# A change to a kernel

A Trainium2 kernel in raw Bass. Each change is traced through the code before it is run; then its result is given, and at the end why.

## The inputs

From the reference program:

~~~python
D_MODEL = 1024
BATCH = 1
SEQ = 128
DEPTH = 2
DEC_BATCH = 1
DEC_SEQ = 256
PAST_LEN = 128
GRID_W = 64
N_MIXERS = 2
N_HEADS = 16
N_KV_HEADS = 4
HEAD_DIM = D_MODEL // N_HEADS
Q_PER_KV = N_HEADS // N_KV_HEADS
ROPE_THETA = 10000.0
Q_BLOCK = 128
POOL_WINDOWS = (2, 4, 8, 16)
N_POOL_GROUPS = len(POOL_WINDOWS)
POOL_GROUP_DIM = D_MODEL // N_POOL_GROUPS
N_EXPERT_GROUPS = 4
EXPERTS_PER_GROUP = 8
N_EXPERTS = N_EXPERT_GROUPS * EXPERTS_PER_GROUP
TOP_K_IN_GROUP = 2
D_EXPERT = D_MODEL // 4
N_ATTN_LAYERS = (DEPTH + N_MIXERS - 1) // N_MIXERS
N_POOL_LAYERS = DEPTH // N_MIXERS
N_MOD = 6
EPS = 1e-6
kernel_name = "hybrid_diffusion_gqa_pool_hmoe_step"
F32 = jnp.float32
_drawn_inputs = setup_inputs
def setup_inputs(seed: int = 0) -> dict:
    key = jax.random.key(seed)
    ks = jax.random.split(key, 24)
    def nrm(k, shape, s):
        return jax.random.normal(k, shape, F32) * s
    dq = (N_HEADS + 2 * N_KV_HEADS) * HEAD_DIM
    return {
        "x_prompt": nrm(ks[0], (BATCH, SEQ, D_MODEL), 1.0),
        "x_sample": nrm(ks[1], (DEC_BATCH, DEC_SEQ, D_MODEL), 1.0),
        "c": nrm(ks[2], (DEC_BATCH, D_MODEL), 1.0),
        "cache_k": nrm(ks[3], (DEC_BATCH, N_ATTN_LAYERS, PAST_LEN, N_KV_HEADS, HEAD_DIM), 1.0),
        "cache_v": nrm(ks[4], (DEC_BATCH, N_ATTN_LAYERS, PAST_LEN, N_KV_HEADS, HEAD_DIM), 1.0),
        "c_ctx": nrm(ks[5], (D_MODEL,), 1.0),
        "norm_mix_g": 1.0 + nrm(ks[6], (DEPTH, D_MODEL), 0.02),
        "norm_ffn_g": 1.0 + nrm(ks[7], (DEPTH, D_MODEL), 0.02),
        "ada_w": nrm(ks[8], (DEPTH, D_MODEL, N_MOD * D_MODEL), D_MODEL ** -0.5),
        "ada_b": nrm(ks[9], (DEPTH, N_MOD * D_MODEL), 0.02),
        "attn_w_qkv": nrm(ks[10], (N_ATTN_LAYERS, D_MODEL, dq), D_MODEL ** -0.5),
        "attn_q_norm": 1.0 + nrm(ks[11], (N_ATTN_LAYERS, HEAD_DIM), 0.02),
        "attn_k_norm": 1.0 + nrm(ks[12], (N_ATTN_LAYERS, HEAD_DIM), 0.02),
        "attn_w_o": nrm(ks[13], (N_ATTN_LAYERS, N_HEADS * HEAD_DIM, D_MODEL), (N_HEADS * HEAD_DIM) ** -0.5),
        "pool_w": nrm(ks[14], (N_POOL_LAYERS, N_POOL_GROUPS, POOL_GROUP_DIM, POOL_GROUP_DIM), POOL_GROUP_DIM ** -0.5),
        "pool_scale": 1.0 + nrm(ks[15], (N_POOL_LAYERS, D_MODEL), 0.1),
        "moe_w_group": nrm(ks[16], (DEPTH, D_MODEL, N_EXPERT_GROUPS), D_MODEL ** -0.5),
        "moe_w_expert": nrm(ks[17], (DEPTH, N_EXPERT_GROUPS, D_MODEL, EXPERTS_PER_GROUP), D_MODEL ** -0.5),
        "moe_w_gate": nrm(ks[18], (DEPTH, N_EXPERTS, D_MODEL, D_EXPERT), D_MODEL ** -0.5),
        "moe_w_up": nrm(ks[19], (DEPTH, N_EXPERTS, D_MODEL, D_EXPERT), D_MODEL ** -0.5),
        "moe_w_down": nrm(ks[20], (DEPTH, N_EXPERTS, D_EXPERT, D_MODEL), D_EXPERT ** -0.5),
    }
def setup_inputs(seed=0):
    import zlib
    import numpy as np
    out = dict(_drawn_inputs(seed))
    spreads = {}
    factors = {'attn_q_norm': 3.36}
    for name, (base, spread) in spreads.items():
        noise = np.random.default_rng([zlib.crc32(name.encode()), seed]).standard_normal(out[name].shape)
        drawn = base * np.exp(spread * noise) if base else spread * noise
        out[name] = __import__('jax').numpy.asarray(drawn.astype(out[name].dtype))
    for name, factor in factors.items():
        out[name] = (out[name] * factor).astype(out[name].dtype)
    return out
~~~

## The kernel

This version passes the check below. Parts that the changes do not touch are left out, as marked.

~~~python
from contextlib import ExitStack
import numpy as np
import concourse.bass as bass
from concourse import mybir
F32 = mybir.dt.float32
U32 = mybir.dt.uint32
ALU = mybir.AluOpType
ACT = mybir.ActivationFunctionType
AX = mybir.AxisListType
P = 128
D = 1024
KD = D // P
NTOK = 384
TT = NTOK // P
CTX = 128
# ... lines 16 to 20 left out
FE = 256
EPS = 1e-6
SCALE = HD ** -0.5
TC = 64
EXTRA = (2 * NTOK - 1) // TC
NS = NE + 1
TWICE = 25
NT = NS + EXTRA
RING = 4
SLOTS = RING + 2
NBUF = 4
ACH = 512
NCH = 6 * D // ACH
NONE = 4096.0
NMOD = 6 * KD
CONDS = ((0, 0, CTX), (1, CTX, NTOK))
# ... lines 37 to 39 left out
                  ("half", 1), ("place", P), ("tiles", NT), ("rev", NE), ("revg", NG), ("extra", EXTRA), ("full", NTOK // TC - 1),
# ... lines 41 to 48 left out
def constants():
# ... lines 50 to 65 left out
    first = TC * (place + (place > TWICE))
# ... lines 67 to 101 left out
    def __init__(self, eng, sem, n=0):
        self.eng, self.sem, self.n = eng, sem, n
# ... lines 104 to 107 left out
def build(nc, x_prompt, x_sample, c, cache_k, cache_v, c_ctx, norm_mix_g, norm_ffn_g, ada_w, ada_b,
# ... lines 109 to 111 left out
    with ExitStack() as ctx:
        def sb(name, shape, dt=F32):
            return ctx.enter_context(nc.sbuf_tensor(name, shape, dt))
        def sem(name):
            return ctx.enter_context(nc.semaphore(name))
# ... lines 117 to 119 left out
        hT = sb("hT", [P, KD, NTOK])
# ... lines 121 to 126 left out
        gains = sb("gains", [P, 56])
        bias = sb("bias", [P, 2, NMOD])
        condT = sb("condT", [P, KD, 62])
        adas = sb("adas", [P, 4, ACH])
        mods = sb("mods", [P, 2, NMOD, 2])
# ... lines 132 to 134 left out
        ss = sb("ss", [P, 64])
# ... lines 136 to 150 left out
        low = ring[:, 0:2, :].rearrange("p a b -> p (a b)")
        wqkv = [low[:, n * KD * 512:(n + 1) * KD * 512].rearrange("p (k n) -> p k n", k=KD) for n in range(3)]
# ... lines 153 to 162 left out
        ada_place = [high[:, KD * D:], adaw[:, 0].rearrange("p k n -> p (k n)"), adaw[:, 1].rearrange("p k n -> p (k n)"),
# ... lines 164 to 166 left out
        ADA_AT = [TAIL, LEFT, RIGHT, HIGH0, HIGH1] + [(i + 2) % 3 for i in range(5, 2 * NCH - 3)] + [RING3, RING0, RING1]
        ADA_SIGNAL = [at if at < RING3 else at - RING3 for at in ADA_AT]
# ... lines 169 to 182 left out
        BAND_AT = {1: (0, SPAN), 2: (4 * SPAN, SPAN), 0: (8 * SPAN, CTX)}
        def band(t, g):
            first, n = BAND_AT[t]
            return bands[:, first + g * n:first + (g + 1) * n]
# ... lines 187 to 189 left out
        parts = [free[:, 2048:4096], cc[:, 3328:5376], cc[:, 5376:7424]]
        parts = [part.rearrange("p (k d) -> p k d", k=2) for part in parts]
# ... lines 192 to 199 stand in the diff
        more_down = [flat_h[:, 2 * D:3 * D], adas[:, 0:2, :].rearrange("p a n -> p (a n)")]
        IN_X = KD * NTOK // (2 * FE)
        sixth_gu = [xT[:, :, :].rearrange("p k t -> p (k t)"), adas[:, 2:4, :].rearrange("p a n -> p (a n)")]
# ... lines 203 to 208 left out
        bank = [ctx.enter_context(nc.psum_tensor(f"bank{i}", [P, 512], F32)) for i in range(3)]
        pairs = [ctx.enter_context(nc.psum_tensor(f"bank{i}", [P, 2, 512], F32)) for i in (3, 5)]
        bank += [pair[:, i, :] for pair in pairs for i in range(2)]
# ... lines 212 to 218 stand in the diff
        ada_mm, ada_copied, ada_vec, mods_ready = map(sem, ("ada_mm", "ada_copied", "ada_vec", "mods_ready"))
        ss_ready, std_x, dgx_ready = sem("ss_ready"), sem("std_x"), sem("dgx_ready")
        xt_mm, xt_copied, hn_mm, hn_copied, h_ready = map(sem, ("xt_mm", "xt_copied", "hn_mm", "hn_copied", "h_ready"))
        qkv_mm, qkv_copied, qkv_sq, qk_ms, qk_std, qkv_done = map(sem, (
            "qkv_mm", "qkv_copied", "qkv_sq", "qk_ms", "qk_std", "qkv_done"))
        qk_summed = sem("qk_summed")
        qk_mm, qk_copied, k_mm, k_copied = map(sem, ("qk_mm", "qk_copied", "k_mm", "k_copied"))
        sc_mm, sc_max, sc_exp, sc_normed = map(sem, ("sc_mm", "sc_max", "sc_exp", "sc_normed"))
        pt_mm, pt_copied, pt3_mm, pt3_copied, pv_mm, o_copied = map(sem, (
            "pt_mm", "pt_copied", "pt3_mm", "pt3_copied", "pv_mm", "o_copied"))
        side_mm, side_copied = sem("side_mm"), sem("side_copied")
        mix_mm = {n: sem(f"mix_mm{n}") for n in (0, 2)}
        x_new = {n: sem(f"x_new{n}") for n in (0, 2)}
        sq_ready, st_mm, std_ready, root_ready, xr_ready, h_new, h_ctx = map(sem, (
            "sq_ready", "st_mm", "std_ready", "root_ready", "xr_ready", "h_new", "h_ctx"))
        df_mm, df_even, df_odd, band_ready = map(sem, ("df_mm", "df_even", "df_odd", "band_ready"))
        lgT_mm, lgT_copied = sem("lgT_mm"), sem("lgT_copied")
        lg_mm, lg_read, gexp, apart, texp, picked = map(sem, ("lg_mm", "lg_read", "gexp", "apart", "texp", "picked"))
        cnt_mm, over_ready, over_mm, slots_ready = map(sem, ("cnt_mm", "over_ready", "over_mm", "slots_ready"))
        hb_mm, hb_copied, tab_mm, idx_ready, xg_clear = map(sem, (
            "hb_mm", "hb_copied", "tab_mm", "idx_ready", "xg_clear"))
        s_rowsout = sem("s_rowsout")
        s_win = [sem(f"s_win{b}") for b in range(SLOTS)]
        s_wout = [sem(f"s_wout{b}") for b in range(SLOTS)]
        s_last_half = sem("s_last_half")
# ... lines 244 to 248 left out
        s_xg = [sem(f"s_xg{b}") for b in range(NBUF)]
        s_y = [sem(f"s_y{b}") for b in range(NBUF)]
        xs_w, xs_g, xs_y, x_idx, x_products, x_moved, x_silu, x_down = (
            [sem(f"{n}{l}") for l in range(2)] for n in (
# ... lines 253 to 268 left out
        xg_mm, xgT_ready, gu_mm, silu_ready, hid_ready, hid_mm, hidT_ready, down_mm, y_ready = map(sem, (
            "xg_mm", "xgT_ready", "gu_mm", "silu_ready", "hid_ready", "hid_mm", "hidT_ready", "down_mm", "y_ready"))
        s_xin = [[sem(f"s_xin{t}{k}") for k in range(2)] for t in range(TT)]
        std_t = sem("std_t")
        results_in, extras_over, gates_mm, y_order = map(sem, ("results_in", "extras_over", "gates_mm", "y_order"))
        x1_mm, x1_copied, gates_read, x_sum = map(sem, ("x1_mm", "x1_copied", "gates_read", "x_sum"))
# ... lines 275 to 283 left out
        MODS_STEP = 4
# ... lines 285 to 290 stand in the diff
        POOL_ORDER = tuple(range(KD))
# ... lines 292 to 296 left out
        def mod(l, i, k, cond):
            return mods[:, l, i * KD + k, cond:cond + 1]
        block = ctx.enter_context(nc.Block())
        @block.sync
        def _(sp):
# ... lines 302 to 308 stand in the diff
                    sp.dma_start(ring[:, b, 0:2 * KD * FE], w).then_inc(arrived, 16)
                elif b == RING:
                    sp.dma_start(more_gu, w).then_inc(arrived, 16)
                else:
                    sp.dma_start(sixth_gu[0], w[:, 0:IN_X * 2 * FE]).then_inc(arrived, 16)
                    sp.dma_start(sixth_gu[1], w[:, IN_X * 2 * FE:KD * 2 * FE]).then_inc(arrived, 16)
            def load_out(l, e, b, arrived, halves=(0, 1)):
                w = moe_w_out[l, bass.ds(e, 1)].rearrange("o p n -> (o p) n")
                if b < RING:
                    sp.dma_start(ring[:, b, 2 * KD * FE:], w).then_inc(arrived, 16)
                elif b == RING:
                    for j in halves:
                        sp.dma_start(more_down[j], w[:, j * D:(j + 1) * D]).then_inc(arrived, 16)
                else:
                    sp.dma_start(sixth_down, w).then_inc(arrived, 16)
            def load_expert(l, b):
                load_in(l, b, b, s_win[b])
                load_out(l, b, b, s_wout[b])
# ... lines 327 to 341 stand in the diff
            for i in range(8, 2 * NCH - 3):
                load_ada(i)
            for l in range(2):
                if l == 0:
# ... lines 346 to 351 left out
                        load_expert(l, b)
# ... lines 353 to 359 stand in the diff
                    for b in (2, 3):
# ... lines 361 to 369 left out
                load_out(l, RING, RING, s_wout[RING], halves=(0,))
# ... lines 371 to 377 stand in the diff
                load_out(l, RING + 1, RING + 1, s_wout[RING + 1])
# ... lines 379 to 393 left out
                first = SLOTS + 1
# ... lines 395 to 403 left out
                for half, arrived in enumerate((s_win[b], s_last_half)):
                    columns = slice(half * KD * FE, (half + 1) * KD * FE)
                    sp.dma_start(ring[:, b, columns], moe_w_in[l, bass.ds(e, 1), :, columns].rearrange("o p n -> (o p) n")).then_inc(arrived, 16)
# ... lines 407 to 521 left out
        def _(act):
            A = nc.scalar
# ... lines 524 to 531 left out
            for i in range(2):
                A.activation(condT[:, :, 30 + i], gains[:, 40 + 8 * i:48 + 8 * i], ACT.Silu).then_inc(cond_ready, 1)
            act.wait_ge(s_const, 16)
            for n, t in enumerate(QTILES):
# ... lines 536 to 539 left out
                A.activation(free[:, t * D:(t + 1) * D], xtok[:, t, :], ACT.Square,
                             accum_out=ss[:, t:t + 1]).then_inc(ss_ready, 1)
                act.wait_ge(ss_ready, n + 1)
# ... lines 543 to 559 stand in the diff
                    act.wait_ge(qk_summed, g // 3)
                else:
                    act.wait_ge(xt_mm, 6)
                A.activation(tmp[0][:, n * 512:n * 512 + w], b[:, 0:w], ACT.Square).then_inc(qkv_sq, 1)
                if g == 7:
                    n_k = 0
                    for (kind, kt, _), b in zip(TURNED, TURNED_BANKS):
                        if kind == "k":
# ... lines 568 to 570 left out
                            for (parity, kv) in ((0, 0), (1, 0), (0, 1), (1, 1)):
                                last = A.activation(kT[64 * parity:64 * parity + 64, kv::2, (kt + 1) * P:(kt + 2) * P],
# ... lines 573 to 579 stand in the diff
            sides = 0
            for u in range(STEPS):
                if u < NU:
# ... lines 583 to 589 left out
                    for j in range(2):
                        last = A.activation(probs[:, u % 4, j, 0:nk], pairs[u % 2][:, j, 0:nk], ACT.Exp,
                                            bias=ss[:, 60 + 2 * (u % 2) + j:61 + 2 * (u % 2) + j],
# ... lines 593 to 599 stand in the diff
                    act.wait_ge(pt3_mm, v + 1)
                    if v >= 4:
                        act.wait_ge(pv_mm, v // 4)
                    A.activation(probsT[:, kv % 2, 2, 256 * i:256 * i + 256], bank[PT3_BANK][:, 0:256], ACT.Copy)\
# ... lines 604 to 608 left out
                if u in SIDE:
                    job = SIDE[u]
                    four = bank[0][:, :].rearrange("p (k t) -> p k t", k=4)
                    if job[0] == "o":
                        t, c2 = UNITS[4 * job[1]][0], job[1] % 2
                        act.wait_ge(pv_mm, job[1] + 1)
                        A.activation(hT[:, 4 * c2:4 * c2 + 4, t * P:(t + 1) * P], four, ACT.Copy).then_inc(o_copied, 1)
                    else:
                        sides += 1
                        act.wait_ge(side_mm, sides)
                        if job[0] == "q":
                            A.activation(qT[:, 4 * job[1]:4 * job[1] + 4, 0:P], four, ACT.Copy).then_inc(side_copied, 1)
                        else:
                            for (parity, kv) in ((0, 0), (1, 0), (0, 1), (1, 1)):
                                last = A.activation(kT[64 * parity:64 * parity + 64, kv::2, 0:P],
                                                    four[64 * kv:64 * kv + 64, 0:2], ACT.Copy)
                            last.then_inc(side_copied, 1)
            def norm_act(n):
# ... lines 627 to 629 left out
                for i in range(KD):
                    k = POOL_ORDER[i] if n == 2 else i
# ... lines 632 to 638 stand in the diff
                A.activation(ss[:, 8:11], bank[STAT_BANKS[m]][:, NTOK:NTOK + TT], ACT.Sqrt, scale=1.0 / (32 * D), bias=C("eps"))\
                    .then_inc(std_ready, 1)
            def modulate_act(n, l, scale, shift, place):
                for k in range(KD):
                    act.wait_ge(xr_ready, n // 2 * KD + k + 1)
                    A.activation(place(k), hT[:, k, CTX:NTOK], ACT.Identity, bias=mod(l, shift, k, 1),
                                 scale=mod(l, scale, k, 1)).then_inc(h_new, 1)
            for l in range(2):
                if l:
                    A.activation(ss[:, 7:8], C("eps"), ACT.Sqrt)
                    def square(n):
                        t = TILES_BACK[n]
                        act.wait_ge(x_sum, n + 1)
                        A.activation(junk, xtok[:, t, :], ACT.Square, accum_out=ss[:, t:t + 1]).then_inc(ss_ready, 1)
# ... lines 653 to 655 left out
                    def raw(n):
                        t, q = TILES_BACK[n // 2], n % 2
                        act.wait_ge(xt_mm, 6 + n + 1)
                        A.activation(xT[:, 4 * q:4 * q + 4, t * P:(t + 1) * P],
                                     bank[RAW_BANKS[n % 2]][:, :].rearrange("p (k t) -> p k t", k=4), ACT.Copy)\
                            .then_inc(xt_copied, 1)
# ... lines 662 to 668 left out
                    for k in range(0, KD, 2):
                        act.wait_ge(df_mm, k + 1)
                        for cond, a, b in CONDS:
                            last = A.activation(diff[:, k, a:b], bank[DIFF_BANKS[k]][:, a:b], ACT.Identity,
                                                bias=constant[:, k, cond:cond + 1], scale=mod(1, 1, k, cond))
# ... lines 674 to 722 left out
                for t in TILES_BACK if l == 0 else range(TT):
                    act.dma_start(parts[t][:, 1], res_dram[l][NTOK + t * P:NTOK + (t + 1) * P, :]).then_inc(s_xin[t][1], 16)
# ... lines 725 to 729 left out
        def _(dve):
# ... lines 731 to 733 left out
            V.tensor_copy(gains[:, 40:56], bank[3][:, 0:16]).then_inc(rows_read, 1)
            def scale_x(n):
# ... lines 736 to 738 left out
                V.tensor_scalar(dg[:, t], ident, ss[:, 12 + t:13 + t], None, ALU.mult).then_inc(dgx_ready, 1)
            def turned(n):
                dve.wait_ge(hn_mm, n + 1)
                t, q = QTILES[n // 2], n % 2
                V.tensor_copy(hT[:, 4 * q:4 * q + 4, t * P:(t + 1) * P],
                              bank[6 + n % 2][:, :].rearrange("p (k t) -> p k t", k=4)).then_inc(hn_copied, 1)
# ... lines 745 to 752 left out
            V.tensor_copy(gains[:, 0:40], bank[3][:, 0:40]).then_inc(rows_read, 1)
            V.tensor_copy(bias[:, :, :].rearrange("p l m -> p (l m)"), bank[3][:, 64:160]).then_inc(rows_read, 1)
            dve.wait_ge(rows_read, 3)
            def modulation(n, l, a, b):
                vectors_of(n, l, a * KD, b * KD)
            def vectors_of(n, l, a, b):
                cols = bank[VECTOR_BANK[n]][:, l * 2 * NMOD + 2 * a:l * 2 * NMOD + 2 * b]
                m = mods[:, l, a:b, :]
                order(V.tensor_tensor(m, cols.rearrange("p (m c) -> p m c", c=2),
                                      bias[:, l, a:b].unsqueeze(2).to_broadcast([P, b - a, 2]), ALU.add))
            def scales(l, i, first):
# ... lines 764 to 778 stand in the diff
            def qk_stats(g):
                dve.wait_ge(qkv_sq, 3 * g + 3)
                V.tensor_reduce(ss[:, 20:40], tmp[0].rearrange("p (h d) -> p h d", d=HD), AX.X, ALU.add)\
                    .then_inc(qk_summed, 1)
                dve.wait_ge(qk_summed, g + 1)
                V.tensor_scalar(ss[:, 20:40], ss[:, 20:40], 1.0 / HD, EPS, ALU.mult, ALU.add).then_inc(qk_ms, 1)
            def qk_norm(g):
                t = QTILES[g]
# ... lines 787 to 819 left out
            for u in range(STEPS):
# ... lines 821 to 844 left out
                    V.tensor_copy(probsT[:, kv % 2, 0:nb, 256 * i:256 * i + 256],
                                  bank[PT_BANK][:, 0:256 * nb].rearrange("p (k t) -> p k t", k=nb)).then_inc(pt_copied, 1)
# ... lines 847 to 854 stand in the diff
                    d = WO_STEPS[u]
                    dve.wait_ge(mix_mm[0], d + 1)
                    V.scalar_tensor_tensor(xT[:, d, CTX:NTOK], bank[WO_BANKS[d % 2]][:, 0:NTOK - CTX], mod(0, 2, d, 1),
                                           xT[:, d, CTX:NTOK], ALU.mult, ALU.add).then_inc(x_new[0], 1)
            for d in range(KD):
                dve.wait_ge(mix_mm[0], KD + d + 1)
                V.scalar_tensor_tensor(xT[:, d, 0:CTX], bank[3 + d % 2][:, 0:CTX], mod(0, 2, d, 0),
                                       xT[:, d, 0:CTX], ALU.mult, ALU.add).then_inc(x_new[0], 1)
            def add_pooled():
                for i, k in enumerate(POOL_ORDER):
                    dve.wait_ge(mix_mm[2], i + 1)
                    for cond, a, b in CONDS:
                        V.scalar_tensor_tensor(xT[:, k, a:b], bank[POOL_BANKS[i]][:, a:b], mod(1, 2, k, cond),
                                               xT[:, k, a:b], ALU.mult, ALU.add).then_inc(x_new[2], 1)
            def norm_dve(n, l, scale, shift, place):
                m = n // 2
                dve.wait_ge(std_ready, m * 2 + 2)
                order(V.reciprocal(ss[:, 12:15], ss[:, 8:11]))
                V.tensor_tensor(dg[:, :, :], ident.unsqueeze(1).to_broadcast([P, TT, P]),
# ... lines 874 to 881 stand in the diff
                V.tensor_tensor(hT[:, 0, :], xT[:, 0, :], rstd, ALU.mult).then_inc(xr_ready, 1)
                for k in range(KD):
                    if k + 1 < KD:
                        V.tensor_tensor(hT[:, k + 1, :], xT[:, k + 1, :], rstd, ALU.mult).then_inc(xr_ready, 1)
                    dve.wait_ge(xr_ready, m * KD + k + 1)
                    V.tensor_scalar(place(k), hT[:, k, 0:CTX], mod(l, scale, k, 0), mod(l, shift, k, 0),
                                    ALU.mult, ALU.add).then_inc(h_ctx, 1)
# ... lines 889 to 895 left out
            def router(l):
                lg = bank[7][:, 0:108].rearrange("p (t e) -> p t e", t=TT)
                e32 = [rt[:, 160 + 96 * i:256 + 96 * i].rearrange("p (t e) -> p t e", t=TT) for i in range(5)]
                masked, first, second, both, work = e32
# ... lines 900 to 910 left out
                V.tensor_tensor(both, first, second, ALU.add).then_inc(picked, 1)
                V.tensor_tensor(far, m2, m1, ALU.subtract).then_inc(apart, 1)
                V.tensor_tensor(ge.rearrange("p (t g) -> p t g", t=TT), lg[:, :, 0:NG],
                                gbest.unsqueeze(2).to_broadcast([P, TT, NG]), ALU.subtract).then_inc(lg_read, 1)
# ... lines 915 to 964 left out
                V.tensor_scalar(gidx[:, :], bank[3][:, 0:NT], 2.0, C("half"), ALU.mult, ALU.add).then_inc(idx_ready, 1)
# ... lines 966 to 978 left out
                V.tensor_scalar(sidx[:, :], bank[6][:, 0:NT], 2.0, C("half"), ALU.mult, ALU.add).then_inc(idx_ready, 1)
                order(V.tensor_copy(wm[:, :, 0], bank[6][:, NT:2 * NT]))
            def experts(l):
# ... lines 982 to 1034 left out
                def extra(j):
# ... lines 1036 to 1048 left out
                    V.scalar_tensor_tensor(yout[:, 0], gdiff, wcur[:, 0, 1:2], glat, ALU.mult, ALU.add)\
                        .then_inc(x_moved[l], 1)
                    dve.wait_ge(x_moved[l], j * 6 + 5)
                    dve.wait_ge(x_down[l], j + 2)
                    V.scalar_tensor_tensor(yout[:, 0], bank[4][:, :], wcur[:, 0, 0:1], yout[:, 0], ALU.mult, ALU.mult)\
# ... lines 1054 to 1062 stand in the diff
            def scale_tile(n):
                t = TILES_BACK[n]
                dve.wait_ge(std_t, n + 1)
                order(V.reciprocal(ss[:, 12 + t:13 + t], ss[:, 4 + t:5 + t]))
                first, m = BAND_AT[t]
                part = bands[:, first:first + len(WINDOWS) * m]
                dve.wait_ge(s_bands, 16)
                V.tensor_scalar(part, part, ss[:, 12 + t:13 + t], None, ALU.mult).then_inc(band_ready, 1)
# ... lines 1071 to 1074 left out
            def second_part(l, t):
                dve.wait_ge(s_xin[t][1], l * 16 + 16)
                V.tensor_tensor(xtok[:, t, :], xtok[:, t, :], parts[t][:, 1], ALU.add).then_inc(x_sum, 1)
# ... lines 1078 to 1081 left out
            V.memset(ss[:, 18:19], 0.0).then_inc(mods_ready, 1)
# ... lines 1083 to 1106 left out
        def _(pe):
# ... lines 1108 to 1111 left out
            def ada(i):
                n = set_of(i)
                c = 30 - 2 * (i - SETS[n])
                if i == 0:
                    pe.wait_ge(cond_ready, 2)
                pe.wait_ge(s_adaw[ADA_SIGNAL[i]], 16 * ADA_USE[i])
                out = bank[SET_BANK[n]]
                w = ada_place[ADA_AT[i]].rearrange("p (k n) -> p k n", k=KD)
                for half in range(2):
                    for j in range(4):
                        k = 4 * half + j
                        last = T.matmul(out[32 * j:32 * j + 32, :], condT[:, k, c:c + 32], w[:, k],
                                        start=i == SETS[n] and half == 0, stop=i + 1 == SETS[n + 1] and half == 1,
                                        skip_group_check=True)
                last.then_inc(ada_mm, 1)
            def vectors(n):
                pe.wait_ge(ada_copied, n + 1)
# ... lines 1129 to 1135 stand in the diff
                t, q = QTILES[n // 2], n % 2
                pe.wait_ge(dgx_ready, n // 2 + 1)
                if n >= 2:
                    pe.wait_ge(hn_copied, n - 1)
# ... lines 1140 to 1147 left out
            def raw(n):
                t, q = n // 2, n % 2
                if n >= 2:
                    pe.wait_ge(xt_copied, n - 1)
                for k in range(4):
# ... lines 1153 to 1170 stand in the diff
                    pe.wait_ge(qkv_done, t)
                else:
                    pe.wait_ge(s_cache, 32)
                src = cache[:, 0] if t == 0 else qkv[:, t, HEADS * HD:NORMED] if kind == "k" else qkv[:, t, 512 * q:512 * q + 512]
                for k in range(4 if kind == "q" else 2):
# ... lines 1176 to 1196 stand in the diff
                if g in AFTER_QKV:
                    ada(AFTER_QKV[g])
# ... lines 1199 to 1201 left out
            pe.wait_ge(qk_copied, 4)
            pe.wait_ge(k_copied, 3)
# ... lines 1204 to 1210 stand in the diff
                    pe.wait_ge(o_copied, job[1] + 1)
                else:
                    pe.wait_ge(side_copied, sides)
            sides = 0
            for u in range(STEPS):
                if u < NU:
                    t, kv, i = UNITS[u]
                    keys = slice(0, P) if t == 0 else slice(P, KEYS)
# ... lines 1219 to 1222 left out
                    for j in range(2):
                        last = T.matmul(pairs[u % 2][:, j, 0:keys.stop - keys.start],
                                        qT[64 * j:64 * j + 64, 2 * kv + i, t * P:(t + 1) * P],
# ... lines 1226 to 1232 stand in the diff
                if u in SIDE and SIDE[u][0] == "o":
# ... lines 1234 to 1274 left out
                if u in WO_STEPS:
                    d = WO_STEPS[u]
                    if d == 0:
                        pe.wait_ge(s_wo, 16)
# ... lines 1279 to 1285 stand in the diff
                        last = T.matmul(bank[WO_BANKS[d % 2]][:, 0:NTOK - CTX], wo[:, k, d * P:(d + 1) * P], hT[:, k, CTX:NTOK],
# ... lines 1287 to 1289 left out
            for d in range(KD):
                if d >= 2:
                    pe.wait_ge(x_new[0], KD + d - 1)
                for k in range(KD):
                    last = T.matmul(bank[3 + d % 2][:, 0:CTX], wo[:, k, d * P:(d + 1) * P], hT[:, k, 0:CTX],
# ... lines 1295 to 1299 left out
            def norm_pe(n):
# ... lines 1301 to 1304 left out
                for k in range(KD):
                    pe.wait_ge(sq_ready, m * KD + k + 1)
                    j = 32 * (k % 4)
                    last = T.matmul(stat[j:j + 32, 0:NTOK], ones[:, 0:32], sq[:, k], start=k < 4, stop=k >= 4,
# ... lines 1309 to 1311 left out
                for t in range(TT):
                    last = T.matmul(stat[:, NTOK + t:NTOK + t + 1], sums[:, t * P:(t + 1) * P], ones[:, 0:1],
# ... lines 1314 to 1320 stand in the diff
            for l in range(2):
# ... lines 1322 to 1328 stand in the diff
                for k in range(KD):
                    pe.wait_ge(h_new, l * KD + k + 1)
                    pe.wait_ge(h_ctx, l * KD + k + 1)
                    last = T.matmul(bank[7][0:NG + NE, 0:NTOK], wr[:, l, k, :], hT[:, k, :], start=k == 0, stop=k == KD - 1)
# ... lines 1333 to 1461 left out
                def step(s, q, turn=0, more=True, old=2):
                    at, prior = place_of(q), place_of(q - 1)
                    gate_up(s, q % 2, at % SLOTS, turn + at // SLOTS, old=old >= 1)
                    if more:
# ... lines 1466 to 1472 stand in the diff
                rows_T(1, 1)
                hidden_T(0, 0, old=False)
                gate_rows()
                first = 3
                pe.wait_ge(x1_copied, l * 6 + 6)
                for s in range(1, first):
# ... lines 1479 to 1500 left out
                extra_tiles(pe, n_extra, extra)
# ... lines 1502 to 1508 stand in the diff
                        a, b = COLUMNS[t]
                        return T.matmul(bank[DIFF_BANKS[k]][:, a:b], xtok[:, t, k * P:(k + 1) * P], band(t, k // 2),
                                        start=n == 0, stop=n == 2, skip_group_check=True)
                    def raw(n):
                        t, q = TILES_BACK[n // 2], n % 2
                        if n >= 2:
                            pe.wait_ge(xt_copied, 6 + n - 1)
                        for k in range(4):
                            last = T.transpose(bank[RAW_BANKS[n % 2]][:, k * P:(k + 1) * P],
                                               xtok[:, t, (4 * q + k) * P:(4 * q + k + 1) * P], ident)
                        last.then_inc(xt_mm, 1)
# ... lines 1520 to 1584 left out
~~~

## The check

Each version is built for the chip and then run in the instruction-level simulator with its race detector on. The run must end, and the outputs must be finite and agree with the reference within bounds. A version can fail by a data race, a semaphore race, a deadlock, NaN or inf, wrong values, a read of memory that it has not written, or a refusal by the build. The simulator fills memory that was never written with NaN and refuses most reads of bytes that still belong to an earlier tile. The race detector takes semaphore waits and drains, with what follows from them, as order. Queue order serves between TensorE's matmuls and transposes, except in the row-tile case below; on another engine it does not order a compute instruction's write after an earlier compute instruction's read, whatever the distance. It also counts as data races, when nothing orders them, two engines on one PSUM bank and 32-partition quadrant, reads included; two matmuls from different row tiles of one tiling mode into one bank and quadrant; and two Pool instructions in which different Q7 cores both read or both write the same 16 partitions, the cores being counted from each operand's start partition. A wait on an engine's compute instruction covers its earlier compute instructions. Most reads of SBUF or PSUM bytes last written under another tensor's name are refused, padding included.

## Change 1, to the kernel above

~~~diff
--- before.py
+++ after.py
@@ -192,8 +192,9 @@
         diff = cc[:, 0:KD * NTOK].rearrange("p (k t) -> p k t", k=KD)
         poolw = hT[:, :, :].rearrange("p k t -> p (k t)")[:, 0:2 * D].rearrange("p (g k n) -> p g k n", g=4, k=2)
         flat_h = hT[:, :, :].rearrange("p k t -> p (k t)")
-        SETS = (0, 4, 10, 21, 2 * NCH)
-        SET_BANK, VECTOR_BANK = (0, 1, 2, 2), (2, 0, 2, 2)
+        SETS = (0, 2, 4, 10, 21, 2 * NCH)
+        SET_BANK, VECTOR_BANK, SET_ROWS = (0, 0, 1, 2, 2), (1, 1, 0, 2, 2), (0, 1, 0, 2, 3)
+        CHUNK = [0, 2, 1, 3] + list(range(4, 2 * NCH))
         def set_of(i):
             return sum(i >= first for first in SETS) - 1
         more_gu = cc[:, 4096:8192]
@@ -212,7 +213,7 @@
         bank.append(ctx.enter_context(nc.psum_tensor("bank7", [P, 512], F32)))
         s_const, s_cond, s_rows, s_x, s_wo, s_cache, s_wr, s_qg, s_bands, s_pool, s_out, s_xc = map(sem, (
             "s_const", "s_cond", "s_rows", "s_x", "s_wo", "s_cache", "s_wr", "s_qg", "s_bands", "s_pool", "s_out", "s_xc"))
-        s_wqkv = [sem(f"s_wqkv{n}") for n in range(3)]
+        s_wqkv_first, s_wqkv_low, s_wqkv_high = map(sem, ("s_wqkv_first", "s_wqkv_low", "s_wqkv_high"))
         s_adaw = [sem(f"s_adaw{i}") for i in range(5)]
         pool_order, dve_order = sem("pool_order"), sem("dve_order")
         cond_zero, rows_mm, rows_read, cond_ready = map(sem, ("cond_zero", "rows_mm", "rows_read", "cond_ready"))
@@ -285,6 +286,7 @@
         WO_STEPS = {19 + d: d for d in range(KD)}
         WO_BANKS = (7, 2)
         QTILES = (1, 2, 0)
+        QKV_BANKS = (2, 3, 4, 5, 6, 7, 5, 6, 7)
         TURNED = (("q", 1, 0), ("q", 1, 1), ("k", 1, 0), ("k", 0, 0), ("k", 2, 0), ("q", 2, 0), ("q", 2, 1))
         TURNED_BANKS = (3, 4, 5, 1, 2, 3, 4)
         PT_BANK, PT3_BANK = 1, 7
@@ -302,7 +304,7 @@
             def load_ada(i):
                 if ADA_PRIOR[i] >= 0:
                     sp.wait_ge(ada_mm, ADA_PRIOR[i] + 1)
-                sp.dma_start(ada_place[ADA_AT[i]], ada_w[i // NCH, i % NCH]).then_inc(s_adaw[ADA_SIGNAL[i]], 16)
+                sp.dma_start(ada_place[ADA_AT[i]], ada_w[CHUNK[i] // NCH, CHUNK[i] % NCH]).then_inc(s_adaw[ADA_SIGNAL[i]], 16)
             def load_in(l, e, b, arrived):
                 w = moe_w_in[l, bass.ds(e, 1)].rearrange("o p n -> (o p) n")
                 if b < RING:
@@ -327,15 +329,19 @@
             sp.dma_start(con[:, :], consts).then_inc(s_const, 16)
             sp.dma_start(xtok[:, 1:3, :], x_sample[0].rearrange("(t p) d -> p t d", p=P)).then_inc(s_x, 16)
             sp.dma_start(xtok[:, 0, :], x_prompt[0]).then_inc(s_xc, 16)
-            def load_qkv(n):
-                sp.dma_start(wqkv[n].rearrange("p k n -> p (k n)"), attn_w_qkv[n]).then_inc(s_wqkv[n], 16)
-            for i in range(4):
-                load_ada(i)
-            load_qkv(0)
-            load_qkv(1)
-            load_ada(4)
-            load_qkv(2)
-            for i in range(5, 8):
+            def load_qkv(first, end, half, arrived):
+                w = low[:, 0:3 * KD * 512].rearrange("p (n c) -> p n c", n=3)
+                columns = slice(4 * half * 512, 4 * (half + 1) * 512)
+                sp.dma_start(w[:, first:end, columns],
+                             attn_w_qkv[first:end, :, columns].rearrange("n p c -> p n c")).then_inc(arrived, 16)
+            load_ada(0)
+            load_ada(1)
+            load_qkv(0, 1, 0, s_wqkv_first)
+            load_qkv(1, 3, 0, s_wqkv_low)
+            load_ada(2)
+            load_ada(3)
+            load_qkv(0, 3, 1, s_wqkv_high)
+            for i in range(4, 8):
                 load_ada(i)
             sp.wait_ge(ada_mm, 5)
             sp.dma_start(wo.rearrange("p k n -> p (k n)"), attn_w_o).then_inc(s_wo, 16)
@@ -353,7 +359,7 @@
                     sp.wait_ge(mix_mm[0], 2 * KD)
                     load_expert(l, 2)
                     sp.dma_start(ring[:, 3, 0:KD * FE], moe_w_in[l, 3, :, 0:KD * FE]).then_inc(s_win[3], 16)
-                    sp.wait_ge(ada_vec, 2)
+                    sp.wait_ge(ada_vec, 3)
                     load_out(l, RING, RING, s_wout[RING], halves=(1,))
                 else:
                     sp.wait_ge(extras_over, 1)
@@ -371,7 +377,7 @@
                 if l == 0:
                     sp.wait_ge(s_xg[0], 16)
                     sp.dma_start(bands, bands_in).then_inc(s_bands, 16)
-                    sp.wait_ge(ada_vec, 3)
+                    sp.wait_ge(ada_vec, 4)
                 sp.wait_ge(x1_mm, l * 6 + 6)
                 sp.wait_ge(xg_mm, l * NS + 1)
                 load_in(l, RING + 1, RING + 1, s_win[RING + 1])
@@ -543,17 +549,18 @@
                 A.activation(ss[:, 4 + t:5 + t], ss[:, t:t + 1], ACT.Sqrt, scale=1.0 / D, bias=C("eps")).then_inc(std_x, 1)
             def set_copy(n):
                 act.wait_ge(ada_mm, SETS[n + 1])
-                A.activation(adas[:, n, :], bank[SET_BANK[n]][:, :], ACT.Copy).then_inc(ada_copied, 1)
+                A.activation(adas[:, SET_ROWS[n], :], bank[SET_BANK[n]][:, :], ACT.Copy).then_inc(ada_copied, 1)
             for n in range(6):
                 act.wait_ge(xt_mm, n + 1)
                 t, q = n // 2, n % 2
                 A.activation(xT[:, 4 * q:4 * q + 4, t * P:(t + 1) * P],
                              bank[4 + n % 2][:, :].rearrange("p (k t) -> p k t", k=4), ACT.Copy).then_inc(xt_copied, 1)
             set_copy(0)
+            set_copy(1)
             for g in range(9):
                 t, n = QTILES[g // 3], g % 3
                 act.wait_ge(qkv_mm, g + 1)
-                b = bank[5 + g % 3]
+                b = bank[QKV_BANKS[g]]
                 A.activation(qkv[:, t, n * 512:(n + 1) * 512], b[:, :], ACT.Copy).then_inc(qkv_copied, 1)
                 w = min(512, NORMED - n * 512)
                 if g >= 3:
@@ -573,7 +580,7 @@
                                                     four[64 * kv:64 * kv + 64], ACT.Copy)
                             last.then_inc(k_copied, 1)
                 if g == 6:
-                    set_copy(1)
+                    set_copy(2)
                 if n == 2:
                     act.wait_ge(qk_ms, g // 3 + 1)
                     A.activation(ss[:, 40:60], ss[:, 20:40], ACT.Sqrt).then_inc(qk_std, 1)
@@ -593,7 +600,7 @@
                                             accum_out=rt[:, 2 * u + j:2 * u + j + 1])
                     last.then_inc(sc_exp, 1)
                 if u == 18:
-                    set_copy(2)
+                    set_copy(3)
                 if 2 <= u < NU + 2 and UNITS[u - 2][0]:
                     v = u - 2
                     t, kv, i = UNITS[v]
@@ -632,7 +639,7 @@
                     act.wait_ge(x_new[n], (KD + k + 1, 0, 2 * (i + 1))[n])
                     A.activation(sq[:, i], xT[:, k, :], ACT.Square).then_inc(sq_ready, 1)
                 if n == 2:
-                    set_copy(3)
+                    set_copy(4)
                 act.wait_ge(st_mm, m * 3 + 1)
                 A.activation(sums, bank[STAT_BANKS[m]][:, 0:NTOK], ACT.Copy).then_inc(std_ready, 1)
                 act.wait_ge(st_mm, m * 3 + 2)
@@ -764,15 +771,25 @@
                 m = mods[:, l, i * KD:(i + 1) * KD, :]
                 order(V.tensor_scalar(m, m, 1.0, None, ALU.add))
                 order(V.tensor_tensor(m, m, gains[:, first:first + KD].unsqueeze(2).to_broadcast([P, KD, 2]), ALU.mult))
-            dve.wait_ge(ada_vec, 1)
-            modulation(0, 0, 0, 2)
-            scales(0, 1, 0)
-            V.memset(ss[:, 15:16], 0.0).then_inc(mods_ready, 1)
-            dve.wait_ge(hn_copied, 6)
-            for cond, a, b in reversed(CONDS):
-                for k in range(KD):
-                    V.tensor_scalar(hT[:, k, a:b], hT[:, k, a:b], mod(0, 1, k, cond), mod(0, 0, k, cond),
+            for half in range(2):
+                dve.wait_ge(ada_vec, half + 1)
+                for i in range(2):
+                    m = mods[:, 0, i * KD + 4 * half:i * KD + 4 * half + 4, :]
+                    cols = bank[VECTOR_BANK[half]][:, 8 * (2 * half + i):8 * (2 * half + i + 1)]
+                    order(V.tensor_tensor(m, cols.rearrange("p (m c) -> p m c", c=2),
+                                          bias[:, 0, i * KD + 4 * half:i * KD + 4 * half + 4].unsqueeze(2).to_broadcast([P, 4, 2]),
+                                          ALU.add))
+                m = mods[:, 0, KD + 4 * half:KD + 4 * half + 4, :]
+                order(V.tensor_scalar(m, m, 1.0, None, ALU.add))
+                order(V.tensor_tensor(m, m, gains[:, 4 * half:4 * half + 4].unsqueeze(2).to_broadcast([P, 4, 2]), ALU.mult))
+                V.memset(ss[:, 15:16], 0.0).then_inc(mods_ready, 1)
+                dve.wait_ge(hn_copied, 6)
+                for k in range(4 * half, 4 * half + 4):
+                    V.tensor_scalar(hT[:, k, CTX:NTOK], hT[:, k, CTX:NTOK], mod(0, 1, k, 1), mod(0, 0, k, 1),
                                     ALU.mult, ALU.add).then_inc(h_ready, 1)
+            for k in range(KD):
+                V.tensor_scalar(hT[:, k, 0:CTX], hT[:, k, 0:CTX], mod(0, 1, k, 0), mod(0, 0, k, 0),
+                                ALU.mult, ALU.add).then_inc(h_ready, 1)
             dve.wait_ge(s_qg, 32)
             dve.wait_ge(s_const, 16)
             order(V.tensor_scalar(qg[:, 0, :], qg[:, 0, :], SCALE, None, ALU.mult))
@@ -847,8 +864,8 @@
                 if u == QK_NORM_STEP:
                     qk_norm(2)
                 if u == MODS_STEP:
-                    dve.wait_ge(ada_vec, 2)
-                    modulation(1, 0, 2, 5)
+                    dve.wait_ge(ada_vec, 3)
+                    modulation(2, 0, 2, 5)
                     scales(0, 4, 16)
                     V.memset(ss[:, 16:17], 0.0).then_inc(mods_ready, 1)
                 if u in WO_STEPS:
@@ -874,8 +891,8 @@
                                 ss[:, 12:15].unsqueeze(2).to_broadcast([P, TT, P]), ALU.mult).then_inc(root_ready, 1)
                 rstd = bank[STAT_BANKS[m]][:, 0:NTOK]
                 if n == 2:
-                    dve.wait_ge(ada_vec, 4)
-                    vectors_of(3, 1, 4 * KD + KD // 2, 6 * KD)
+                    dve.wait_ge(ada_vec, 5)
+                    vectors_of(4, 1, 4 * KD + KD // 2, 6 * KD)
                     scales(1, 4, 24)
                     V.memset(ss[:, 16:17], 0.0).then_inc(mods_ready, 1)
                 dve.wait_ge(st_mm, m * 3 + 3)
@@ -1054,9 +1071,9 @@
                         .then_inc(x_moved[l], 1)
                 extra_tiles(dve, n_extra, extra)
             norm_dve(0, 0, 4, 3, lambda k: hT[:, k, 0:CTX])
-            dve.wait_ge(ada_vec, 3)
-            modulation(2, 0, 5, 6)
-            vectors_of(2, 1, 0, 4 * KD + KD // 2)
+            dve.wait_ge(ada_vec, 4)
+            modulation(3, 0, 5, 6)
+            vectors_of(3, 1, 0, 4 * KD + KD // 2)
             V.memset(ss[:, 17:18], 0.0).then_inc(mods_ready, 1)
             router(0)
             experts(0)
@@ -1129,7 +1146,7 @@
                 a, b = SETS[n], SETS[n + 1]
                 out = bank[VECTOR_BANK[n]][:, 8 * a:8 * b].rearrange("p (c j x) -> p j c x", j=4, x=2)
                 for j in range(4):
-                    last = T.matmul(out[:, j], adas[:, n, j * P:(j + 1) * P],
+                    last = T.matmul(out[:, j], adas[:, SET_ROWS[n], j * P:(j + 1) * P],
                                     C("sel")[:, 0:2 * (b - a)].rearrange("p (c x) -> p c x", x=2), start=True, stop=True)
                 last.then_inc(ada_vec, 1)
             for n in range(6):
@@ -1153,18 +1170,17 @@
                     last = T.transpose(bank[4 + n % 2][:, k * P:(k + 1) * P],
                                        xtok[:, t, (4 * q + k) * P:(4 * q + k + 1) * P], ident)
                 last.then_inc(xt_mm, 1)
-            for i in range(4):
-                ada(i)
-                if i < TT:
-                    raw(2 * i)
-                    raw(2 * i + 1)
+            for n in range(6):
+                raw(n)
+            ada(0)
+            ada(1)
             vectors(0)
             def turn(n):
                 (kind, t, q), b = TURNED[n], TURNED_BANKS[n]
                 if n == 2:
                     pe.wait_ge(qkv_sq, 7)
                 elif n == 3:
-                    pe.wait_ge(ada_copied, 2)
+                    pe.wait_ge(ada_copied, 3)
                 elif n >= 5:
                     pe.wait_ge(qk_copied, n - 4)
                 if t:
@@ -1176,21 +1192,39 @@
                     last = T.transpose(bank[b][:, k * P:(k + 1) * P], src[:, k * P:(k + 1) * P], ident)
                 last.then_inc(qk_mm if kind == "q" else k_mm, 1)
             pe.wait_ge(xt_copied, 6)
+            pe.wait_ge(hn_copied, 6)
+            def qkv_part(g, steps):
+                t, n = QTILES[g // 3], g % 3
+                for k in steps:
+                    last = T.matmul(bank[QKV_BANKS[g]][:, :], hT[:, k, t * P:(t + 1) * P], wqkv[n][:, k, :],
+                                    start=k == 0, stop=k == KD - 1)
+                return last
+            for g in (0, 3, 1, 4, 2, 5):
+                if g < 2:
+                    pe.wait_ge(s_wqkv_low if g else s_wqkv_first, 16)
+                if g == 0:
+                    for k in range(4):
+                        pe.wait_ge(h_ready, k + 1)
+                        qkv_part(g, (k,))
+                else:
+                    qkv_part(g, range(4))
+                if g == 1:
+                    ada(2)
+                elif g == 4:
+                    ada(3)
+                elif g == 2:
+                    vectors(1)
+            pe.wait_ge(h_ready, KD)
             for g in range(9):
-                t, n = QTILES[g // 3], g % 3
-                pe.wait_ge(s_wqkv[n], 16)
-                if g >= 3:
+                if g == 0:
+                    pe.wait_ge(s_wqkv_high, 16)
+                if g >= 6:
                     pe.wait_ge(qkv_sq, g - 2)
-                for k in range(KD):
-                    if g == 0:
-                        pe.wait_ge(h_ready, k + 1)
-                    if g == 6:
-                        pe.wait_ge(h_ready, 2 * KD)
-                    last = T.matmul(bank[5 + g % 3][:, :], hT[:, k, t * P:(t + 1) * P], wqkv[n][:, k, :],
-                                    start=k == 0, stop=k == KD - 1)
-                last.then_inc(qkv_mm, 1)
+                if g == 6:
+                    pe.wait_ge(h_ready, 2 * KD)
+                qkv_part(g, range(4 if g < 6 else 0, KD)).then_inc(qkv_mm, 1)
                 if g == 0:
-                    pe.wait_ge(mods_ready, 1)
+                    pe.wait_ge(mods_ready, 2)
                 if g == 7:
                     for n in range(2, len(TURNED)):
                         turn(n)
@@ -1204,7 +1238,7 @@
             def side_free(u):
                 n = SIDE_STEPS.index(u)
                 if n == 0:
-                    pe.wait_ge(mods_ready, 2)
+                    pe.wait_ge(mods_ready, 3)
                     return
                 job = SIDE[SIDE_STEPS[n - 1]]
                 if job[0] == "o":
@@ -1226,7 +1260,7 @@
                                         kT[64 * j:64 * j + 64, kv, keys], start=True, stop=True)
                     last.then_inc(sc_mm, 1)
                 if u == 1:
-                    vectors(1)
+                    vectors(2)
                     ada(10)
                 if u in ADA_STEPS:
                     ada(ADA_STEPS[u])
@@ -1279,7 +1313,7 @@
                         pe.wait_ge(o_copied, 4)
                         pe.wait_ge(pt3_copied, 16)
                     if d == 1:
-                        pe.wait_ge(ada_copied, 3)
+                        pe.wait_ge(ada_copied, 4)
                     if d >= 2:
                         pe.wait_ge(x_new[0], d - 1)
                     for k in range(KD):
@@ -1314,7 +1348,7 @@
                                     start=True, stop=True)
                 last.then_inc(st_mm, 1)
                 if n == 2:
-                    vectors(3)
+                    vectors(4)
                 pe.wait_ge(root_ready, m + 1)
                 T.matmul(stat[:, 0:NTOK], ones, dg[:, :, :].rearrange("p t n -> p (t n)"),
                          start=True, stop=True).then_inc(st_mm, 1)
@@ -1322,7 +1356,7 @@
                 norm_pe(2 * l)
                 if l == 0:
                     pe.wait_ge(x_new[0], KD)
-                    vectors(2)
+                    vectors(3)
                 busy(3 if l else 0)
                 if l == 0:
                     pe.wait_ge(s_wr, 160)
@@ -1466,7 +1500,7 @@
                         rows_T(s + 1, (q + 1) % NBUF)
                     down(s - 1, (q + 1) % 2, prior % SLOTS, turn + prior // SLOTS, old=old >= 2)
                     hidden_T(s, q % 2)
-                pe.wait_ge(mods_ready, 3 + 2 * l)
+                pe.wait_ge(mods_ready, 4 + 2 * l)
                 rows_T(0, 0, old=False)
                 busy(2)
                 gate_up(0, 0, 0, 0, old=False)
@@ -1502,7 +1536,7 @@
                 if l == 0:
                     ada(21)
                     T.matmul(bank[3][:, 0:2], ident, C("sel")[:, 0:2], start=True, stop=True).then_inc(extras_over, 1)
-                    pe.wait_ge(mods_ready, 4)
+                    pe.wait_ge(mods_ready, 5)
                     COLUMNS = {1: (CTX, CTX + SPAN), 2: (NTOK - SPAN, NTOK), 0: (0, CTX)}
                     def window(k, n):
                         t = TILES_BACK[n]
~~~

### Trace

1. Inventory, in diff order.
 - SETS splits the first ada set into two of two chunks; SET_BANK, VECTOR_BANK, SET_ROWS and CHUNK follow.
 - `s_wqkv[3]` becomes first/low/high.
 - QKV_BANKS gives g=0..8 banks 2,3,4,5,6,7,5,6,7.
 - SP: ada sources go through CHUNK; QKV weights load in three pieces; `ada_vec` waits become 3 and 4.
 - ACT: `set_copy` uses row SET_ROWS; calls become 0,1,2,3,4.
 - DVE: first modulation and hT update run in two halves; later set numbers and `ada_vec` waits rise by one.
 - PE: raw first, then ada(0), ada(1), vectors(0); QKV in two passes; `ada_copied`, `mods_ready` and vectors indices rise by one.

2. Set arithmetic. Sets are chunks 0-1, 2-3, 4-9, 10-20, 21-23. In `ada`, `c = 30 - 2 * (i - SETS[n])` is 30 for i=0 and 2, 28 for i=1 and 3, so each set fills rows 0-3 of every 32. `start=i == SETS[n] and half == 0` fires at i=0 and i=2. `vectors(0)` writes columns 0:16 of bank 1, `vectors(1)` 16:32. With b-a=2, `sel[:, 0:4]` and `out[:, j]` both hold 2×2 columns. Shapes agree.

3. Does CHUNK put the right vector where DVE reads it? i=0..3 load chunks 0,2,1,3: shift k0-3, scale k0-3, shift k4-7, scale k4-7. DVE reads columns `8 * (2 * half + i)`: half 0 takes slots 0 and 1, half 1 slots 2 and 3. Targets `i * KD + 4 * half` give m=0:4, 8:12, 4:8, 12:16. Gains 4*half:4*half+4 match the old `scales(0, 1, 0)`. The +1 touches only the scale rows. Each write is wrapped in `order` before the next read; the Trainium skill's Vector page says that its DRAIN does not make a read-after-write safe even on one engine. One PSUM input per instruction, with bias in SBUF, is legal.

4. Bank 1: can `vectors(1)` on PE collide with DVE's half 0 read? PE meets `pe.wait_ge(h_ready, k + 1)` for k=0..3 in g=0 before reaching `vectors(1)`. The first h_ready increment follows DVE's bank 1 reads. Closed. Half 1 reads after `ada_vec` 2. ada(4) next writes bank 1 in the second pass, after `pe.wait_ge(h_ready, KD)`; increments 5-8 follow the half 1 reads.

5. Bank 0: ada(2) overwrites what set_copy(0) reads. `vectors(0)` waits `ada_copied` 1 first on PE. set_copy(1) waits `ada_mm` 4, and vectors(1) waits `ada_copied` 2. vectors(2) writes bank 0 columns 32:80 at u==1 after `ada_copied` 3; DVE's `modulation(2, 0, 2, 5)` reads 32:80. The first side job waits mods_ready 3, behind that read.

6. QKV banks, first use. Banks 4 and 5 held raw transposes: `pe.wait_ge(xt_copied, 6)`. Banks 6 and 7 held the hn outputs read by DVE: the added `pe.wait_ge(hn_copied, 6)`. Bank 3 held the rows copied to gains and bias; DVE issued those before h_ready 1, and g=1 comes after g=0's four waits. Bank 2 no longer takes vectors(0); no earlier reader is printed.

7. Open groups. Six half-finished sums sit in banks 2-7, one each, and ada(2), ada(3) and vectors(1) use banks 0 and 1. The skill's PSUM page makes `first_mm` clear only its own bank, so no partial sum loses its bits. Second pass starts at k=4 with start false, and stops at k=7.

8. Bank reuse. g=6 on bank 5 waits `qkv_sq` 4, which is g=3's square; g=7 waits 5 (g=4), g=8 waits 6 (g=5). Banks and counts match. Turn 0 on bank 3 and turn 1 on bank 4 wait `qkv_done` 1, which follows qkv_sq 3, so g=1 and g=2 are read. Turn 2 on bank 5 waits qkv_sq 7, covering g=6. Turn 3 on bank 1 waits ada_copied 3, that is set_copy(2). Turn 4 on bank 2 waits qkv_done 2. The site of turns 0 and 1 is left out, but their own waits protect them.

9. hT. DVE half 1 writes k=4..7 columns CTX:NTOK while PE reads k=0..3 there: disjoint. The context updates write columns 0:128, which PE reads only from g=6, after `h_ready` 16 = 4+4+8. g=3..5 first halves read tile 2, inside CTX:NTOK, and are covered by h_ready 4.

10. Weight loads. Ring slot is 4096 + 2048 = 6144 words, so `low` is 12288 = 3·4096, exactly the new view. Columns 0:2048 are k=0..3, 2048:4096 k=4..7. g=0 and g=3 need first; g=1,4,2,5 need low, waited at g=1; second pass waits high at g=0. Each semaphore has one DMA of 16, so no mixed count arises. Source and destination are both [p, n, c].

11. Deadlock? SP queues ada 0-3 and all QKV pieces before waiting on `ada_mm` beyond the initial places. PE: ada(0) needs `cond_ready`, ada(0) and ada(1) need their loads, and vectors(0) needs only ACT's set_copy(0), reached after six raw copies already issued. ACT then blocks in set_copy(1) for ada(3); PE reaches ada(3) with DVE's h_ready 1-4, which needs only ada_vec 1. Then vectors(1) releases half 1. ACT begins g=0 afterwards, and nothing in the first pass waits for it. AFTER_QKV is left out; chunks 4-9 are the same six as before and precede set_copy(2) in the same way.

12. adas rows. SET_ROWS=(0,1,0,2,3). set_copy(2) overwrites row 0 after `ada_mm` 10, and ada(9) follows vectors(0) on PE, so the read has ended. `more_down[1]` takes rows 0:2 after ada_vec 3, which covers vectors(0), (1), (2). `sixth_gu[1]` takes rows 2:4 after ada_vec 4, covering row 2. Row 3 keeps its old time.

13. mods_ready totals: 2 after the halves, 3 at MODS_STEP, 4 after set 3, 5 at the ss[:,18:19] memset, 6 in norm 2. Waits 2, 3, 4, 5, 6 (`4 + 2 * l`) match. The two memsets of ss[:,15:16] are separated by DVE's own `order` waits. `ada_vec` waits 3, 4, 5 and `ada_copied` 4 before bank 2's WO use also match.

14. Weighing. No fault was met. The riskiest access is `vectors(1)` writing bank 1, which DVE has just read; `pe.wait_ge(h_ready, k + 1)` closes it. What remains is unseen users of bank 2 or of the shifted counters. The forecast is that the version will pass.

Verdict before the run: it passes the check (chance of passing: 87 in 100).

### Result

The version passed the check. It also gave the right result on a Trainium2 chip.

## Why change 1 passed

A near version failed with a data race:

~~~text
RaceCondition: Single-core race (core 0)
READ(adas) without proper synchronization with prior op WRITE(adas) that updates s_wout4 to 16, but this READ only waited on s_wout4 >= 0. The prior op is SDMA packets on HWDGE queue of SP (qSPDynamicHW) engines 0,1,2,3,4,5,6,7,8,9,10,11,12,13,14,15 (#38 on engine 0).
Prior Instruction I-111 :  SP DMACopy wait:S[ada_vec]>=3 out=[dt.float32@adas_set:[[2048, 128], [1, 1024]]] in=[dt.float32@in_moe_w_out_set+1049600:[[2048, 128], [1, 1024]]] queue=qSPDynamicHW mode=Copy oob_is_err=True cce_op=AluOpType.bypass single_packet=False ant_dge_precooked=True  update:S[s_wout4]+=16
[cut]
~~~

From that version to this one:

~~~diff
--- before.py
+++ after.py
@@ -1261,5 +1261,5 @@
                     last.then_inc(sc_mm, 1)
                 if u == 1:
-                    vectors(1)
+                    vectors(2)
                     ada(10)
                 if u in ADA_STEPS:
@@ -1349,5 +1349,5 @@
                 last.then_inc(st_mm, 1)
                 if n == 2:
-                    vectors(3)
+                    vectors(4)
                 pe.wait_ge(root_ready, m + 1)
                 T.matmul(stat[:, 0:NTOK], ones, dg[:, :, :].rearrange("p t n -> p (t n)"),
@@ -1357,5 +1357,5 @@
                 if l == 0:
                     pe.wait_ge(x_new[0], KD)
-                    vectors(2)
+                    vectors(3)
                 busy(3 if l else 0)
                 if l == 0:
~~~

The place most easily broken is the numbering of `vectors` calls on TensorE. SP refills `adas` rows 0:2, through `more_down[1]`, after `sp.wait_ge(ada_vec, 3)`. Each call increments `ada_vec` once, so that wait counts calls and does not look at which set was read. The rule comes from the code: the third call or an earlier one must be the last reader of rows 0 and 1. With `SET_ROWS = (0, 1, 0, 2, 3)` that is set 2, and the `u == 1` line is `vectors(2)`, after sets 0 and 1. The later calls, `vectors(3)` and `vectors(4)`, read rows 2 and 3.

In the near version the `u == 1` call was still `vectors(1)`. It read row 1 a second time and raised `ada_vec` to 3, while row 0, holding set 2, was unread. I-111 waited `S[ada_vec]>=3` and wrote 1024 elements of `adas` per partition, which is rows 0:2. The call before the first router was `vectors(2)`, which reads row 0. It is likely the READ that "only waited on s_wout4 >= 0"; the printed part of the message does not name it.

The trace in hindsight. The forecast was right. Step 12 decided it: "`more_down[1]` takes rows 0:2 after ada_vec 3, which covers vectors(0), (1), (2)", exactly what the near version lacked. The last step ranked the bank 1 access as riskier; that one is closed by `pe.wait_ge(h_ready, k + 1)` as stated. Recounted: `mods_ready` reaches 6, `h_ready` 4+4+8 = 16, `low` 2 × 6144 = 3 × 4096.

Steps 4 and 11 lean on the left-out `AFTER_QKV`, step 11 also on `ADA_PRIOR`, step 8 on where turns 0 and 1 are called, and step 13 on `order`. The pass settles, for the checker, the doubts about unseen users of bank 2 and of the shifted counters.

To carry over. When a change splits one stage into two and renumbers the stages, check each call's index against the count that frees its buffer: a semaphore that counts calls guards a row only if the call that reaches the awaited value, or an earlier call, is that row's last reader.
